# A change to a kernel

A Trainium2 kernel in Tile. Each change is traced through the code before it is run; then its result is given, and at the end why.

## The inputs

From the reference program:

~~~python
D_MODEL = 1024
BATCH = 1
SEQ = 512
DEPTH = 1
RET_HEADS = 8
RET_DK = 64
RET_DV = 128
DN_HEADS = 8
DN_DK = 128
DN_DV = 128
CHUNK = 128
SHORT_CONV = 4
FFN_CONV = 3
D_FF = 2816
ROPE_BASE = 10000.0
EPS = 1e-6
GN_EPS = 1e-5
RET_QK = RET_HEADS * RET_DK
RET_V = RET_HEADS * RET_DV
DN_QK = DN_HEADS * DN_DK
DN_V = DN_HEADS * DN_DV
SPLITS = (RET_QK, RET_QK, RET_V, RET_V, DN_QK, DN_QK, DN_V, DN_V, DN_HEADS, DN_HEADS, D_MODEL, D_MODEL)
D_IN = sum(SPLITS)
DN_CONV_CH = 2 * DN_QK + DN_V
kernel_name = "retention_gated_deltanet_convffn_hybrid"
_drawn_inputs = setup_inputs
def setup_inputs(seed: int = 0) -> dict:
    key = jax.random.key(seed)
    ks = jax.random.split(key, 20)
    f32 = jnp.float32
    nrm = lambda k, shape, s: jax.random.normal(k, shape, f32) * s
    dt = jnp.exp(jax.random.uniform(ks[6], (DEPTH, DN_HEADS), f32, np.log(1e-3), np.log(1e-1)))
    return {
        "x": jax.random.normal(ks[0], (BATCH, SEQ, D_MODEL), f32),
        "g_mix": 1.0 + nrm(ks[1], (DEPTH, D_MODEL), 0.05),
        "w_in": nrm(ks[2], (DEPTH, D_MODEL, D_IN), D_MODEL ** -0.5),
        "ret_norm_g": 1.0 + nrm(ks[3], (DEPTH, RET_V), 0.05),
        "dn_conv_w": nrm(ks[4], (DEPTH, SHORT_CONV, DN_CONV_CH), SHORT_CONV ** -0.5),
        "dn_a_log": jnp.log(jax.random.uniform(ks[5], (DEPTH, DN_HEADS), f32, 1.0, 16.0)),
        "dn_dt_bias": dt + jnp.log(-jnp.expm1(-dt)),
        "dn_norm_g": 1.0 + nrm(ks[7], (DEPTH, DN_DV), 0.05),
        "w_ret_br": nrm(ks[8], (DEPTH, RET_V, D_MODEL), RET_V ** -0.5),
        "w_dn_br": nrm(ks[9], (DEPTH, DN_V, D_MODEL), DN_V ** -0.5),
        "w_o": nrm(ks[10], (DEPTH, D_MODEL, D_MODEL), D_MODEL ** -0.5),
        "g_ffn": 1.0 + nrm(ks[11], (DEPTH, D_MODEL), 0.05),
        "w_up": nrm(ks[12], (DEPTH, D_MODEL, 2 * D_FF), D_MODEL ** -0.5),
        "ffn_conv_w": nrm(ks[13], (DEPTH, FFN_CONV, 2 * D_FF), FFN_CONV ** -0.5),
        "ffn_conv_b": nrm(ks[14], (DEPTH, 2 * D_FF), 0.01),
        "w_down": nrm(ks[15], (DEPTH, D_FF, D_MODEL), D_FF ** -0.5),
        "g_final": 1.0 + nrm(ks[16], (D_MODEL,), 0.05),
    }
def setup_inputs(seed=0):
    import zlib
    import numpy as np
    out = dict(_drawn_inputs(seed))
    spreads = {}
    factors = {'ret_norm_g': 3.634, 'dn_norm_g': 3.374, 'ffn_conv_b': 8.0}
    for name, (base, spread) in spreads.items():
        noise = np.random.default_rng([zlib.crc32(name.encode()), seed]).standard_normal(out[name].shape)
        drawn = base * np.exp(spread * noise) if base else spread * noise
        out[name] = __import__('jax').numpy.asarray(drawn.astype(out[name].dtype))
    for name, factor in factors.items():
        out[name] = (out[name] * factor).astype(out[name].dtype)
    return out
~~~

## The kernel

This version passes the check below. Parts that the changes do not touch are left out, as marked.

~~~python
import heapq
import math
from contextlib import ExitStack
import numpy as np
import concourse.bacc as bacc
import concourse.bass as bass
import concourse.tile as tile
from concourse import bass_utils, mybir
F32 = mybir.dt.float32
F32R = mybir.dt.float32r
AF = mybir.ActivationFunctionType
ALU = mybir.AluOpType
PSUM = bass.MemoryType.PSUM
DRAM = bass.MemoryType.DRAM
P = 128
T = 512
D = 1024
NT = T // P
KT = D // P
H = 8
RDK = 64
DFF = 2816
NF = DFF // P
EPS = 1e-6
GN_EPS = 1e-5
DK_SCALE = 128 ** -0.5
RQ, RK, RV, RG, DQ, DK_, DV_, DZ, DB, GR, GD = (
    0, 512, 1024, 2048, 3072, 4096, 5120, 6144, 7168, 7184, 8208)
P_CW, P_RG, P_DG, P_FW, P_FB, P_BA, P_GM, P_GF, P_N = 0, 96, 104, 105, 237, 281, 409, 417, 425
C_ID, C_U, C_QD, C_VD, C_GC, C_RC, C_RS, C_N = 0, 128, 256, 768, 776, 780, 1036, 1292
NK = NF // 2
HK = KT // 2
OUT, DOWN = 4, 5
INNER = (HK, HK, HK, HK, HK, NK)
OUT_ORDER = (0, 5, 2, 3, 4, 1, 6)
PRODUCTS = (("w11", "B11"), ("w12", "B21"), ("s2", "T2"), ("s1", "T1"), ("s3", "T3"), ("s4", "B22"), ("w22", "T4"))
WD = {"w11": 0, "w12": 1, "w21": 2, "w22": 3}
SUMS = (("s1", "w21", "w22"), ("s3", "w11", "w21"), ("s2", "w11", "s1"), ("s4", "w12", "s2"))
def quarter_blocks(s):
    n = INNER[s]
    order = OUT_ORDER if s == OUT else range(len(PRODUCTS))
    return [("q", s, PRODUCTS[p][0], i, min(2, n - 2 * i)) for p in order for i in range((n + 1) // 2)]
def weight_blocks():
    b = []
# ... lines 45 to 58 left out
BLOCKS = weight_blocks()
PLAIN = [b for b in BLOCKS if b[0] != "q"]
class Order:
    HOP = 0.3
    def __init__(self):
        self.clock = 0.0
        self.free = {}
        self.tasks = []
        self.n = 0
        self.now = None
        self.done = None
    def issue(self, engine, us):
        at = self.clock if self.now is None else self.now
        self.done = self.free[engine] = max(self.free.get(engine, 0.0), at) + us
    def product(self, us):
        self.clock += us
        self.done = self.clock
    def spawn(self, gen, after=0.0):
        self.n += 1
        heapq.heappush(self.tasks, ((self.clock if self.now is None else self.now) + after, self.n, gen))
    def poll(self):
        while self.tasks and self.tasks[0][0] <= self.clock:
            at, _, gen = heapq.heappop(self.tasks)
            self.now, self.done = at, None
            try:
                more = next(gen) or 0.0
                at = (at if self.done is None else self.done + self.HOP) + more
                self.n += 1
                heapq.heappush(self.tasks, (at, self.n, gen))
            except StopIteration:
                pass
            self.now = None
    def hold(self, cond):
        while not cond():
            self.clock = max(self.clock, self.tasks[0][0])
            self.poll()
TABLES = (AF.Exp, AF.Silu, AF.Sigmoid)
class Engine:
    def __init__(self, order, name, engine, cost):
        self.order, self.name, self.engine, self.cost = order, name, engine, cost
        self.table = None
    def __getattr__(self, op):
        f = getattr(self.engine, op)
        def call(out, *args, **kw):
            n = math.prod((args[0] if op == "bn_stats" else out).shape[1:])
            us = self.cost(n) + (0.09 if "accum_out" in kw else 0.0)
            if len(args) > 1 and args[1] in TABLES and args[1] != self.table:
                self.table = args[1]
                us += 1.3
            self.order.issue(self.name, us)
            return f(out, *args, **kw)
        return call
class Products:
    def __init__(self, order, engine):
        self.order, self.engine = order, engine
    def matmul(self, out, lhsT, rhs, start, stop, **kw):
        m = max(lhsT.shape[-1], out.shape[-1])
        if lhsT.dtype == F32R:
            self.order.product(0.0135 + max(256, out.shape[-1]) / 2400)
        else:
            self.order.product(max(2 * m, 4 * out.shape[-1], 64) / 2400)
        self.engine.matmul(out, lhsT, rhs, start=start, stop=stop, **kw)
    def transpose(self, out, in_, identity):
        self.order.product(0.108)
        self.engine.transpose(out, in_, identity)
def body(nc, tc, ctx, io):
    sp = nc.sync
    order = Order()
    spawn, poll, hold = order.spawn, order.poll, order.hold
    vec = Engine(order, "vec", nc.vector, lambda n: 0.08 + 0.00104 * n)
    act = Engine(order, "act", nc.scalar, lambda n: 0.12 + 0.00085 * n)
    pool = Engine(order, "pool", nc.gpsimd, lambda n: 0.3 + 0.001 * n)
    pe = Products(order, nc.tensor)
    const = ctx.enter_context(tc.tile_pool(name="const", bufs=1))
    heap = ctx.enter_context(tc.tile_pool(name="heap", bufs=1))
    wp = ctx.enter_context(tc.tile_pool(name="wp", bufs=1))
    mini = ctx.enter_context(tc.tile_pool(name="mini", bufs=1))
    psp = ctx.enter_context(tc.tile_pool(name="psp", bufs=8, space=PSUM))
    dram = ctx.enter_context(tc.tile_pool(name="dram", bufs=1, space=DRAM))
    mix = ExitStack()
    small = mix.enter_context(tc.tile_pool(name="small", bufs=1))
    late = []
    HEAP, HEAP2, RAWB, WB = 61, 18, 4, 4
    def S(name, dt=F32):
        return heap.tile([P, T], dt, name=name, tag="s", bufs=HEAP)
    def S2(name, dt=F32):
        return late[0].tile([P, T], dt, name=name, tag="s2", bufs=HEAP2)
    def s4(name, n=4, bufs=16):
        return mini.tile([P, n], F32, name=name, tag=f"n{n}", bufs=bufs)
    def PS(name):
        return psp.tile([P, T], F32, name=name, tag="ps")
    def v3(ap, n=4):
        return ap.rearrange("p (n f) -> p n f", n=n)
    def bc(ap, f=P):
        return ap.unsqueeze(2).to_broadcast([ap.shape[0], ap.shape[1], f])
    def ck(n, f=P):
        return slice(n * f, (n + 1) * f)
    PW = 0.6
# ... lines 157 to 159 left out
    def fetch():
        while count["fetch"] < len(BLOCKS) and free[0]:
# ... lines 162 to 166 left out
            raw = wp.tile([P, n], F32, name="wraw", tag="wraw", bufs=RAWB)
            if b[0] == "q":
                sp.dma_start(raw, quarter(b[1], b[2])[:, 1024 * b[3]:1024 * b[3] + n])
            else:
                sp.dma_start(raw, io["w"][count["plain"]])
                count["plain"] += 1
            raws[i] = raw
    sums = {(s, n): dram.tile([P, 512 * INNER[s] + 64], F32, name=f"{n}_{s}") for s in range(DOWN + 1) for n, _, _ in SUMS}
    def quarter(s, name):
        if name not in WD:
            assert (s, name) in made
            return sums[s, name]
        return (io["wd"] if s == DOWN else io["wm"][s])[WD[name]]
    made = set()
    def presum(s, parts):
        n = 512 * INNER[s] // parts
        for add in range(2):
            for name, a, b in SUMS:
                for i in range(parts):
                    c = ck(i, n)
                    kw = dict(accum_op=ALU.add) if add else {}
                    nc.gpsimd.dma_start(sums[s, name][:, c], quarter(s, b if add else a)[:, c],
                                        max_dma_last_dim=2048, **kw)
                    if add and i == parts - 1:
                        made.add((s, name))
                    yield
    def pace():
        tick = const.tile([P, 1], F32, name="tick", tag="tick", bufs=2)
        tock = const.tile([P, 1], F32, name="tock", tag="tock", bufs=2)
        act.copy(tick, ones[:, :1])
        pool.tensor_scalar(tock, tick, 1.0, None, ALU.mult)
    def presums(ss, parts, *times):
        todo = (None for s in ss for _ in presum(s, parts))
        for start, end, n in times:
            for i in range(n):
                while order.clock < start + (end - start) * i / n:
                    yield 0.5
                pace()
                if next(todo, 0) == 0:
                    return
                yield
    def weights():
# ... lines 209 to 211 left out
        count["split"] += 1
        while i not in raws:
            yield 0.3
        raw = raws.pop(i)
        n = raw.shape[1]
        hi = wp.tile([P, n], F32R, name="whi", tag="whi", bufs=WB)
        act.copy(hi, raw)
        yield
        lo = wp.tile([P, n], F32R, name="wlo", tag="wlo", bufs=WB)
# ... lines 221 to 225 left out
    def take(kind):
        i = count["take"]
        count["take"] += 1
        assert BLOCKS[i][0] == kind
        hold(lambda: i in ready)
        hi, lo = ready.pop(i)
        n = 8 if kind == "c" else hi.shape[1] // 512
        return v3(hi, n), v3(lo, n)
    def used():
        spawn(weights(), 0.1)
    def mm3(ps, whi, wlo, xhi, xlo, start, stop):
        pe.matmul(ps, whi, xhi, start=start, stop=False)
        pe.matmul(ps, whi, xlo, start=False, stop=False)
        pe.matmul(ps, wlo, xhi, start=False, stop=stop)
    def dense_c(x, name):
        whi, wlo = take("c")
        ps = PS(name)
        for k in range(KT):
            mm3(ps, whi[:, k], wlo[:, k], x[0][k], x[1][k], k == 0, k == KT - 1)
            poll()
        used()
        return ps
    def dense_c_halves(x, names, ready_half, first=None, order_=(0, 1)):
        ws, pss = [], [PS(n) for n in names]
        for hf in order_:
            c = ck(hf, 256)
            for i, ps in enumerate(pss):
                if hf == order_[0]:
                    ws.append(take("c"))
                for k in range(KT):
                    hold(lambda: ready_half(hf, k))
                    if first and i == 0:
                        first(hf, k)
                    mm3(ps[:, c], ws[i][0][:, k], ws[i][1][:, k], x[0][k][:, c], x[1][k][:, c], k == 0, k == KT - 1)
# ... lines 260 to 262 left out
        return pss
    def dense_r(pss, x, k0=0, nb=4, last=KT, done=None, groups=(range(NT),), tail=1):
        blocks = {}
        parts = [ps if isinstance(ps, list) else [(slice(0, T), ps)] for ps in pss]
        def block(i, ts, part=None):
            if i not in blocks:
                blocks[i] = take("r")
            whi, wlo = blocks[i]
            hold(lambda: all(x(k0 + 2 * i + kk, t) for t in ts for kk in range(2)))
            for t in ts:
                for kk in range(2):
                    k = k0 + 2 * i + kk
                    for c, ps in parts[t] if part is None else (part,):
                        mm3(ps, *x(k, t), whi[:, kk, c], wlo[:, kk, c], k == 0, k == last - 1)
                        poll()
        for ts in groups:
            for i in range(nb - tail):
                block(i, ts)
                if ts is groups[-1]:
                    used()
            for t in ts:
                for n, part in enumerate(parts[t]):
                    for i in range(nb - tail, nb):
                        block(i, (t,), part)
                        if ts is groups[-1] and t == ts[-1] and n == len(parts[t]) - 1:
                            used()
                    spawn(done(t, *part))
    def product(p, opnd, nk, accs, tail=0):
        name = PRODUCTS[p][1]
        nb = (nk + 1) // 2
        blocks = {}
        def block(i, t, c, ps, first):
            if i not in blocks:
                blocks[i] = take("q")
            whi, wlo = blocks[i]
            for kk in range(whi.shape[1]):
                k = 2 * i + kk
                hold(lambda: opnd(name, k, t))
                xhi, xlo = opnd(name, k, t)
                s0, s1 = first and k == 0, k == nk - 1
                pe.matmul(ps, xhi, whi[:, kk, c], start=s0, stop=False, skip_group_check=True)
                pe.matmul(ps, xlo, whi[:, kk, c], start=False, stop=False, skip_group_check=True)
                pe.matmul(ps, xhi, wlo[:, kk, c], start=False, stop=s1, skip_group_check=True)
                poll()
        for i in range(nb - tail):
            for t in range(2):
                for c, ps, first, _ in accs[t]:
                    block(i, t, c, ps, first)
            used()
        for t in range(2):
            for n, (c, ps, first, then) in enumerate(accs[t]):
                for i in range(nb - tail, nb):
                    block(i, t, c, ps, first)
                    if t == 1 and n == len(accs[1]) - 1:
                        used()
                spawn(then, 0.1 if tail else 0.1 + 0.7 * t)
    def by_half(x):
        def get(name, k, t):
            return (name, k) in x and tuple(a[:, ck(t)] for a in x[name, k])
        return get
    def halves(a):
        return a[:, ck(0, 256)], a[:, ck(1, 256)]
    def combine(raw, k, nk, y, z):
        b11, b12 = halves(raw[k])
        b21, b22 = halves(raw[k + nk])
        (t3, t1), (t2, t4) = halves(y), halves(z)
        vec.tensor_tensor(t3, b22, b12, ALU.subtract)
        vec.scalar_tensor_tensor(t2, t3, -1.0, b11, ALU.mult, ALU.subtract)
        vec.tensor_tensor(t1, b11, b12, ALU.subtract)
        vec.scalar_tensor_tensor(t4, t2, -1.0, b21, ALU.mult, ALU.subtract)
    full = slice(0, T)
    cst = const.tile([P, 256], F32, name="cst")
    cst2 = small.tile([P, C_N - 256], F32, name="cst2")
    prm = const.tile([P, P_N], F32, name="prm")
    ident = cst[:, C_ID:C_ID + P]
    umask = cst[:, C_U:C_U + P]
    ones = const.tile([P, P], F32, name="ones")
    vec.memset(ones, 1.0)
    mhalf = const.tile([P, 4], F32, name="mhalf")
    vec.memset(mhalf, -0.5)
    def rsqrt(out, ms):
        pool.tensor_tensor(out, ms, mhalf[:, :out.shape[1]], ALU.pow)
    def load_rows(src, n, S=S):
        g = [S(f"{n}{i}") for i in range(2)]
        for i in range(2):
            sp.dma_start(g[i], src[ck(i, T)].partition_broadcast(P))
        return g
    def row_scale(ssq, out):
        r = s4("rs", 1)
        vec.scalar_tensor_tensor(r, ssq[:, :1], EPS, ssq[:, 1:], ALU.add, ALU.add)
        yield
        rsqrt(out, r)
    def half_ssq(ssq, i, half, junk):
        if i == 0:
            act.activation(junk, half, AF.Square, scale=1.0 / 32.0, accum_out=ssq[:, i:i + 1])
        else:
            vec.scalar_tensor_tensor(junk, half, 1.0 / 1024.0, half, ALU.mult, ALU.mult, accum_out=ssq[:, i:i + 1])
    def split(dst_hi, dst_lo, src, scale=None):
        if scale is None:
            act.copy(dst_hi, src)
            yield
            vec.tensor_tensor(dst_lo, src, dst_hi.bitcast(F32), ALU.subtract)
        else:
            act.activation(dst_hi, src, AF.Identity, scale=scale)
            yield
            vec.scalar_tensor_tensor(dst_lo, src, scale, dst_hi.bitcast(F32), ALU.mult, ALU.subtract)
    def transpose4(src, name):
        pt = PS(name)
        for n in range(NT):
            pe.transpose(pt[:, ck(n)], src[:, ck(n)], ident)
        return pt
    xv = io["x"].rearrange("(t p) d -> t p d", p=P)
    x_in = [[S(f"x{t}{i}") for i in range(2)] for t in range(NT)]
    alog = const.tile([P, H], F32, name="alog")
    dtb = const.tile([P, H], F32, name="dtb")
# ... lines 378 to 394 left out
    order.clock = 0.0
# ... lines 396 to 412 left out
    def fetch_more():
        while "G" not in have:
            yield 0.5
        free[0] += RAWB - 2
        fetch()
        yield
    spawn(fetch_more(), 12.0)
    ba_hi = const.tile([P, 8 * 16], F32R, name="ba_hi")
    ba_lo = const.tile([P, 8 * 16], F32R, name="ba_lo")
# ... lines 422 to 429 left out
    def u_tile(k, t):
        return uhi[k][:, ck(t)], ulo[k][:, ck(t)]
    def u_split(hf, k, pt):
        yield from split(uhi[k][:, ck(hf, 256)], ulo[k][:, ck(hf, 256)], pt, prm[:, P_GM + k:P_GM + k + 1])
        u_ready.add((hf, k))
    def u_half(hf):
        while not (xs_all[2 * hf] and xs_all[2 * hf + 1]):
            yield 0.1
        yield 0.5
# ... lines 439 to 449 left out
    def t48(name):
        return const.tile([P, NT, H], F32, name=name)
    def hn(name):
        return const.tile([P, H, NT], F32, name=name)
    def flat(a):
        return a.rearrange("p h n -> p (h n)")
    beta, G, nG, eG, egl, ekd = (hn(n) for n in ("beta", "G", "nG", "eG", "egl", "ekd"))
    g_dram = dram.tile([32, P], F32, name="g_dram")
    e_dram = dram.tile([32, P], F32, name="e_dram")
    have = set()
    def decays(pba):
        ba_c = const.tile([16, T], F32, name="ba_c")
# ... lines 462 to 466 left out
        ba = const.tile([P, NT, 16], F32, name="ba")
        e = const.tile([P, NT, 16], F32, name="e")
        ea = const.tile([P, H], F32, name="ea")
# ... lines 470 to 487 left out
        vec.tensor_tensor(pl, pl, z, ALU.mult)
        vec.scalar_tensor_tensor(pl, ba[:, :, 8:], 0.0, pl, ALU.max, ALU.add)
        gneg = hn("gneg")
        vec.scalar_tensor_tensor(gneg.rearrange("p h n -> p n h"), pl, -1.0,
                                 ea.unsqueeze(1).to_broadcast([P, NT, H]), ALU.mult, ALU.mult)
        num, den = t48("num"), t48("den")
        vec.scalar_tensor_tensor(num, ba[:, :, :8], 0.0, e[:, :, :8], ALU.is_ge, ALU.max)
        vec.tensor_scalar(den, e[:, :, :8], 1.0, None, ALU.add)
        vec.reciprocal(den, den)
# ... lines 497 to 516 left out
        gt = const.tile([32, 2 * P], F32, name="gt")
        vec.tensor_copy(gt, pgt[:32, :2 * P])
        sp.dma_start(g_dram, gt[:, :P])
        sp.dma_start(e_dram, gt[:, P:])
        have.add("G")
    em, egb = {}, {}
    def row_of(d, h):
        return d[4 * h:4 * h + 4, :].rearrange("n f -> (n f)").partition_broadcast(P)
    def decay_tiles(hs):
        while "G" not in have:
            yield 0.3
        for h in hs:
            spawn(decay_tile(h))
            yield 9.0
    def decay_tile(h):
        gb = S(f"gb{h}")
        sp.dma_start(gb, row_of(g_dram, h))
        yield 6.0 if h < GH else 2.6
        for n in range(NT):
            act.activation(gb[:, ck(n)], gb[:, ck(n)], AF.Abs, bias=nG[:, h, n:n + 1])
        act.activation(gb, gb, AF.Exp, scale=-1.0)
        yield
        em[h] = gb
    def conv_silu(ps, ci, name):
        w = prm[:, P_CW + 4 * ci:P_CW + 4 * ci + 4]
        acc = S(name)
        act.activation(acc, ps, AF.Identity, scale=w[:, 3:4])
        yield
        for j in (2, 1, 0):
            s = 3 - j
            vec.scalar_tensor_tensor(acc[:, s:], ps[:, :T - s], w[:, j:j + 1], acc[:, s:], ALU.mult, ALU.add)
        yield
        act.activation(acc, acc, AF.Silu)
        yield
        return acc
    GH = 4
    NS = GH * NT
    NP = 4 * NS
    tts = [small.tile([P, NT, P], F32, name=f"tt{i}") for i in range(GH)]
    tas = [small.tile([P, NT, 64], F32, name=f"ta{i}") for i in range(2)]
    def clear():
        for tl in tts + tas:
            pool.memset(tl, 0.0)
            yield 3.0
    spawn(clear(), 30.0)
    spawn(presums(range(3), 1, (110.0, 325.0, 24)), 30.0)
    a_dram = [dram.tile([4, GH, NT, 32, 32], F32, name=f"a_dram{g}") for g in range(2)]
    x_dram = [dram.tile([4, GH, NT, 32, 32], F32, name=f"x_dram{g}") for g in range(2)]
    R32 = [ck(b, 32) for b in range(4)]
    heads = [dict(h=h, got=set()) for h in range(H)]
    def k_front(hd, ps):
        h = hd["h"]
# ... lines 569 to 575 left out
        A = hd["A"] = S(f"A{h}")
        ktok = hd["ktok"] = S(f"ktok{h}")
        ssk = s4("ssk")
        for n in range(NT):
            act.activation(A[:, ck(n)], pkt[:, ck(n)], AF.Square, accum_out=ssk[:, n:n + 1])
        while "G" not in have:
            yield 0.3
        for n in range(NT):
# ... lines 584 to 589 left out
        yield
        while h not in em:
            yield 0.3
        c1, c2, s = (mini.tile([P, 4], F32, name=n, tag=n, bufs=10) for n in ("c1", "c2", "sr"))
# ... lines 594 to 598 left out
        yield
        pool.affine_select(v3(em[h]), v3(em[h]), [[0, NT], [1, P]], ALU.is_ge, 0.0, base=0, channel_multiplier=-1)
        hd["c1"], hd["c2"] = c1, c2
        yield
        for b in range(4):
            sp.dma_start(a_dram[h // GH][b, h % GH].rearrange("n i j -> i n j"), v3(A)[R32[b], :, R32[b]])
        hd["got"].add("k")
    def row_decay(h):
        gb = S(f"egb{h}")
        sp.dma_start(gb, row_of(e_dram, h))
        return gb
    def q_front(hd, ps):
# ... lines 611 to 618 left out
        for n in range(NT):
            act.activation(junk[:, ck(n)], pqt[:, ck(n)], AF.Square, accum_out=ssq[:, n:n + 1])
        yield
        vec.tensor_scalar(ssq, ssq, EPS, None, ALU.add)
# ... lines 623 to 626 left out
        rqs = hd["rqs"] = mini.tile([P, 4], F32, name="rqs", tag="rqs", bufs=10)
        vec.tensor_scalar(rqs, rq, DK_SCALE, None, ALU.mult)
        while "k" not in hd["got"]:
            yield 0.3
        if gb is None:
# ... lines 632 to 639 left out
        vec.tensor_tensor(qT, qT, gb, ALU.mult)
        hd["got"].add("q")
    def v_front(hd, ps):
        vT = yield from conv_silu(ps, 16 + hd["h"], f"v{hd['h']}")
        while "k" not in hd["got"]:
            yield 0.3
        yield PW
        pvt = transpose4(vT, "pvt")
        yield
        hd["vtok"] = S(f"vtok{hd['h']}")
        for n in range(NT):
            act.activation(hd["vtok"][:, ck(n)], pvt[:, ck(n)], AF.Identity, scale=hd["c1"][:, n:n + 1])
        hd["got"].add("v")
    def solve(g):
        group = heads[g * GH:(g + 1) * GH]
        while not all("k" in hd["got"] for hd in group):
            yield 0.3
        while g > 0 and not all("o" in hd["got"] for hd in heads[(g - 1) * GH:g * GH]):
            yield 0.3
        sa = [heap.tile([P, 32, 16], F32, name=f"sa{i}", tag="s", bufs=HEAP) for i in range(2)]
        adv = a_dram[g].rearrange("b h n i j -> (b h n) i j")
        for i in range(2):
            sp.dma_start(sa[i][:NP], adv[:, :, ck(i, 16)])
        xx = small.tile([P, 32, 32], F32, name="xx", tag="xx", bufs=1)
        tmp = small.tile([P, 32, 32], F32, name="xtmp", tag="xtmp", bufs=1)
        pool.memset(xx[:NP], 0.0)
        pool.memset(xx.rearrange("p a b -> p (a b)")[:NP, ::33], 1.0)
        yield 6.0
        for j in range(31):
            shp = [NP, j + 1, 31 - j]
            a = sa[j // 16][:NP, j + 1:, j % 16].unsqueeze(1).to_broadcast(shp)
            tv, xv_ = tmp[:NP, :j + 1, j + 1:], xx[:NP, :j + 1, j + 1:]
            vec.tensor_tensor(tv, a, xx[:NP, :j + 1, j:j + 1].to_broadcast(shp), ALU.mult)
            vec.tensor_tensor(xv_, xv_, tv, ALU.subtract)
            yield
        sp.dma_start(x_dram[g].rearrange("b h n i j -> (b h n) (i j)"), xx[:NP].rearrange("p a b -> p (a b)"))
        for i, hd in enumerate(group):
            for b in range(4):
                sp.dma_start(tts[i][R32[b], :, R32[b]], x_dram[g][b, i].rearrange("n j i -> j n i"))
        yield 9.0
        for i, hd in enumerate(group):
            spawn(solve_up(hd, i), i * 4.0)
    def solve_up(hd, i):
        tt, ta, A = tts[i], tas[i % 2], v3(hd["A"])
        R = R32
        while i >= 2 and "up" not in heads[hd["h"] - 2]["got"]:
            yield 0.3
        for b, c in ((0, 0), (1, 1), (2, 0)):
            vec.transpose(ta[R[b], :, ck(c, 32)], tt[R[b], :, R[b]])
        pm = PS("pm0")
        for n in range(NT):
            c = ck(n, 32)
            pe.matmul(pm[:32, c], A[R[1], n, R[0]], tt[R[1], n, R[1]], start=True, stop=True)
            pe.matmul(pm[R[1], c], A[R[3], n, R[2]], tt[R[3], n, R[3]], start=True, stop=True)
        yield
        m1 = S("m1")
        vec.tensor_scalar(m1[R[0], :128], pm[:32, :128], -1.0, None, ALU.mult)
        vec.tensor_scalar(m1[R[2], :128], pm[R[1], :128], -1.0, None, ALU.mult)
        yield PW
        pm = PS("pm1")
        for n in range(NT):
            c = ck(n, 32)
            pe.matmul(pm[:32, c], ta[R[0], n, :32], m1[R[0], c], start=True, stop=True)
            pe.matmul(pm[R[1], c], ta[R[2], n, :32], m1[R[2], c], start=True, stop=True)
        yield
        act.copy(tt[R[0], :, R[1]], v3(pm[:32, :128]))
        act.copy(tt[R[2], :, R[3]], v3(pm[R[1], :128]))
        vec.transpose(ta[R[1], :, :32], v3(pm[:32, :128]))
        yield 0.3
        pm = PS("pm2")
        for n in range(NT):
            pe.matmul(pm[:64, ck(n, 64)], A[64:, n, :64], tt[64:, n, 64:], start=True, stop=True)
        yield
        vec.tensor_scalar(m1[:64, 128:384], pm[:64, :256], -1.0, None, ALU.mult)
        yield 0.3
        pm = PS("pm3")
        for n in range(NT):
            pe.matmul(pm[:64, ck(n, 64)], ta[:64, n], m1[:64, 128 + n * 64:192 + n * 64], start=True, stop=True)
        yield
        act.copy(tt[:64, :, 64:], v3(pm[:64, :256]))
        hd["got"].add("up")
        while not {"q", "v"} <= hd["got"]:
            yield 0.3
        yield 0.3
        yield from scan(hd, i)
    doT = {}
    def scan(hd, i):
# ... lines 727 to 730 left out
        for n in range(NT):
            c = ck(n)
            ps = v3(PS("psc"))
            R = hd["vtok"][:, c]
            if n > 0:
                pe.matmul(ps[:, 0], hd["kT"][:, c], st, start=True, stop=True)
                yield
                R = small.tile([P, P], F32, name="R", tag="R", bufs=5)
                vec.scalar_tensor_tensor(R, ps[:, 0], hd["c2"][:, n:n + 1], hd["vtok"][:, c], ALU.mult, ALU.add)
                yield
            pe.matmul(ps[:, 1], tts[i][:, n], R, start=True, stop=True)
            yield
            vn = small.tile([P, P], F32, name="vn", tag="vn", bufs=5)
# ... lines 744 to 751 left out
            if n < NT - 1:
                sn = small.tile([P, P], F32, name="Sn", tag="Sn", bufs=8)
# ... lines 754 to 768 left out
        vec.tensor_tensor(v3(o), v3(o), bc(r), ALU.mult)
        hd["got"].add("o")
        yield PW
        pt = transpose4(o, "pot")
# ... lines 773 to 776 left out
    def scan_ssq(o, ssq):
        junk = small.tile([P, P], F32, name="junk", tag="junk", bufs=2)
        act.activation(junk, o, AF.Square, accum_out=ssq)
        yield
# ... lines 781 to 787 left out
    def rotary(ps, t, name):
        def hv(a):
            return a.rearrange("p (h c) -> p h c", c=64)
        x, y = S(name), S("roty")
        v, yv = hv(ps), hv(y)
        vec.tensor_tensor(hv(x), v, rc[:, t].unsqueeze(1).to_broadcast([P, 8, 64]), ALU.mult)
        vec.tensor_tensor(yv[:, :, :32], v[:, :, 32:], rs[:, t, :32].unsqueeze(1).to_broadcast([P, 8, 32]), ALU.mult)
        vec.tensor_tensor(yv[:, :, 32:], v[:, :, :32], rs[:, t, 32:].unsqueeze(1).to_broadcast([P, 8, 32]), ALU.mult)
        vec.tensor_tensor(x, x, y, ALU.add)
        return x
    def rq_front(t, _, ps):
        x = rotary(ps, t, "qrot")
        yield PW
        pt = transpose4(x, "prqT")
        yield
        q = S(f"rqT{t}")
        vec.tensor_tensor(q, pt, qdec, ALU.mult)
        rqT[t] = v3(q)
    def rk_front(t, _, ps):
        x = rotary(ps, t, f"krot{t}")
        yield PW
        pt = transpose4(x, "prkT")
        yield
        k = S(f"rkT{t}")
        act.copy(k, pt)
        rkT[t], krot[t] = v3(k), v3(x)
    def rv_front(c):
        def done(t, _, ps):
            v = S(f"rv{t}{c}")
            vec.tensor_tensor(v3(v), v3(ps), bc(vdec[:, 4 * c:4 * c + 4]), ALU.mult)
            rv[t][c] = v
            yield
        return done
# ... lines 821 to 823 left out
    E64 = [ck(e, 64) for e in range(2)]
    def ret_scores(hp):
        pss = [PS("prs") for _ in range(2)]
        for n in range(NT):
            for r, ps in zip(E64, pss):
                pe.matmul(ps[:, ck(n)], rkT[n][r, hp], rqT[n][r, hp], start=True, stop=True)
        yield
        sTs = [S("sT") for _ in range(2)]
        for sT, ps in zip(sTs, pss):
            vec.tensor_tensor(v3(sT), v3(ps), umask.unsqueeze(1).to_broadcast([P, NT, P]), ALU.mult)
        return sTs
    def ret_state(hp):
        sts = states[hp] = [None]
        for n in range(NT - 1):
            pk = PS("pkv")[:, :P]
            for e, r in enumerate(E64):
                vv = rv[n][hp // 2][:, ck(2 * hp % 4 + e)]
                pe.matmul(pk[r], krot[n][:, hp, r], vv, start=True, stop=True)
            yield
            st = small.tile([P, P], F32, name="rS", tag="rS", bufs=7)
            if n == 0:
                vec.tensor_copy(st, pk)
            else:
                vec.tensor_tensor(st, pk, sts[n], ALU.add)
            yield
            act.activation(st, st, AF.Identity, scale=gch[:, hp:hp + 1])
            sts.append(st)
            yield
    def ret_out(hp, sTs):
        pos = [PS("pro") for _ in range(2)]
        for n in range(NT):
            for e, po in enumerate(pos):
                vv = rv[n][hp // 2][:, ck(2 * hp % 4 + e)]
                pe.matmul(po[:, ck(n)], sTs[e][:, ck(n)], vv, start=True, stop=(n == 0))
            for r, po in zip(E64 if n else (), pos):
                pe.matmul(po[:, ck(n)], rqT[n][r, hp], states[hp][n][r], start=False, stop=True)
        yield
        for e, po in enumerate(pos):
            spawn(ret_norm(2 * hp + e, po))
    def ret_norm(h, po):
        st6 = small.tile([P, NT, 6], F32, name="st6", tag="st6", bufs=4)
        mv = small.tile([P, NT, 2], F32, name="mv", tag="mv", bufs=4)
# ... lines 866 to 876 left out
            vec.tensor_scalar(ro[:, ck(n)], po[:, ck(n)], mv[:, n, 0:1], rr[:, n:n + 1], ALU.subtract, ALU.mult)
        normed.append(h)
        yield PW
        pt = transpose4(ro, "proT")
        yield
        d = S(f"roT{h}")
        act.activation(d, pt, AF.Identity, scale=prm[:, P_RG + h:P_RG + h + 1])
        roT[h] = d
    def ret_back():
        while any(a is None for a in (*rqT, *rkT, *(b for a in rv for b in a))):
            yield 0.3
        for hp in range(4):
            sTs = yield from ret_scores(hp)
            yield from ret_state(hp)
            spawn(ret_out(hp, sTs))
            yield 8.0
    pba = PS("pba")
    def ba_part(hf, k):
        c = ck(hf, 256)
        mm3(pba[:16, c], ba_hi[:, k], ba_lo[:, k], uhi[k][:, c], ulo[k][:, c], k == 0, k == KT - 1)
        if hf and k == KT - 1:
            spawn(decays(pba), 0.2)
    spawn(decay_tiles(range(GH)))
    def dn_front(g):
        for hd in heads[g * GH:(g + 1) * GH]:
            fronts = (k_front, q_front, v_front)
            names = ("pk", "pq", "pv")
            if hd["h"] == 0:
                pss = dense_c_halves(u, names[:2], lambda hf, k: (hf, k) in u_ready, ba_part)
                for f, ps in zip(fronts, pss):
                    spawn(f(hd, ps))
                fronts, names = fronts[2:], names[2:]
            for f, n in zip(fronts, names):
                spawn(f(hd, dense_c(u, n)))
        spawn(solve(g))
    dn_front(0)
    for front in (rq_front, rk_front, rv_front(0), rv_front(1)):
        if front is rk_front:
            spawn(decay_tiles(range(GH, H)), 65.0)
        dense_r([PS("pr") for _ in range(NT)], u_tile, done=front)
    spawn(ret_back())
    dn_front(1)
    dd, rr_, uu = ({} for _ in range(3))
    u_opnd, d_opnd, r_opnd = ({} for _ in range(3))
    sums_of = {}
    def combine_c(raw, x, c):
        y, z = S(f"{x}y{c}"), S(f"{x}z{c}")
        combine(raw, c, HK, y, z)
        sums_of[x, c] = y, z
    def gate_out(ps, c, src, raw, x):
        sz = S(f"{x}{c}")
        act.activation(sz, ps, AF.Silu)
        while c not in src:
            yield 0.3
        yield
        vec.tensor_tensor(sz, sz, src.pop(c), ALU.mult)
        raw[c] = sz
        yield
    def u_raw():
        for k in (0, 4, 1, 5, 2, 6, 3, 7):
            uu[k] = S(f"ur{k}")
            pool.tensor_tensor(uu[k], uhi[k].bitcast(F32), ulo[k].bitcast(F32), ALU.add)
            yield 3.0
            if k >= HK:
                combine_c(uu, "u", k - HK)
                yield 1.0
# ... lines 943 to 945 left out
    def parts_of(opnd, names, src):
        hi, lo = S("oh", F32R), S("ol", F32R)
        yield from split(hi, lo, src)
        for (name, k), h, l in zip(names, halves(hi), halves(lo)):
            opnd[name, k] = h, l
    def part_of(opnd, name, k, src):
        hi, lo = halves(S("o", F32R))
        yield from split(hi, lo, src)
        opnd[name, k] = hi, lo
    now = [-1]
    def operands_c(opnd, raw, x, gap, since):
        if raw:
            for c in range(HK):
                while now[0] < since[0] or c not in raw:
                    yield 0.5
                spawn(part_of(opnd, "B11", c, raw[c][:, ck(0, 256)]))
                yield gap
            for c in range(HK):
                while now[0] < since[1] or c + HK not in raw:
                    yield 0.5
                spawn(parts_of(opnd, (("B21", c), ("B22", c)), raw[c + HK]))
                combine_c(raw, x, c)
                yield gap
        names = ("T3", "T1"), ("T2", "T4")
        for n, i in enumerate((1, 0)):
            for c in range(HK):
                while (x, c) not in sums_of or now[0] < since[2 + n]:
                    yield 0.5
                spawn(parts_of(opnd, [(name, c) for name in names[i]], sums_of[x, c][i]))
                yield gap
    def late_sums():
        while "up" not in heads[H - 1]["got"]:
            yield 0.5
        for s in (3, OUT):
            yield from presums((s,), 1, (order.clock, order.clock + 65.0, 8))
    for src, raw, x in ((roT, rr_, "r"), (doT, dd, "d")):
        if x == "d":
# ... lines 983 to 986 left out
    def all_operands():
        yield from operands_c(u_opnd, None, "u", 1.2, (0, 0, 0, 0))
        yield from operands_c(d_opnd, dd, "d", 2.0, (8, 9, 12, 13))
# ... lines 990 to 994 left out
    def o_get(name, k, t):
        return (name, t) in o_opnd and tuple(a[:, ck(k)] for a in o_opnd[name, t])
    def o_split(name, t, src):
        hi, lo = S(f"m{name}", F32R), S(f"m{name}", F32R)
        yield from split(hi, lo, src)
        o_opnd[name, t] = hi, lo
# ... lines 1001 to 1027 left out
    def gate_end(s, t, i, r, ps):
        if ps is None:
            act.activation(r, r, AF.Sigmoid)
        else:
            act.activation(r, ps, AF.Sigmoid, scale=-1.0)
        gates[s][t, i] = r
        yield
    def branch_end(s, t, i, r, ps):
        g = gates[s - 2].pop((t, i))
        if ps is None:
            vec.tensor_tensor(r, r, g, ALU.mult)
        else:
            vec.scalar_tensor_tensor(r, ps, -1.0, g, ALU.mult, ALU.mult)
        if s == 2:
            merged[t, i] = r
            return
        vec.tensor_tensor(r, r, merged.pop((t, i)), ALU.add)
        yield
        yield from m_out(t, i, r)
    def matrix(s, opnd):
        res = {}
        end = branch_end if s >= 2 else gate_end
        def copied(t, i, ps, sign=1.0):
            r = res[t, i] = (S2 if s % 2 else S)(f"res{s}")
            act.activation(r, ps, AF.Identity, scale=sign)
            yield
        def ended(t, i, ps, op):
            r = res.pop((t, i))
            vec.tensor_tensor(r, r, ps, op)
            yield
            yield from end(s, t, i, r, None)
        def only(t, i, ps):
            yield from end(s, t, i, (S2 if s % 2 else S)(f"res{s}"), ps)
        def prod(p, accs, tail=0):
            now[0] = len(PRODUCTS) * s + p
            product(p, by_half(opnd), HK, accs, tail)
        A, C = ([PS("py") for _ in range(2)] for _ in range(2))
# ... lines 1065 to 1067 left out
        E = [PS("py") for _ in range(2)]
# ... lines 1069 to 1075 left out
    late.append(ctx.enter_context(tc.tile_pool(name="heap2", bufs=1, reuse_waits="tile")))
# ... lines 1077 to 1087 left out
    ssqs = [s4("ssq1", 2) for _ in range(NT)]
    def o_into(t, i, ps, op, last=False):
        vec.tensor_tensor(h1[t][i], h1[t][i], ps, op)
        yield
# ... lines 1092 to 1106 left out
    def u2_out(t, k4, xs):
        pt = transpose4(xs, "pt")
        yield
        for kk in range(4):
            k = 4 * k4 + kk
            spawn(u2_split(t, k, pt[:, ck(kk)]))
    def u2_split(t, k, ps):
        yield from split(u2hi[k][:, ck(t)], u2lo[k][:, ck(t)], ps, prm[:, P_GF + k:P_GF + k + 1])
        u2_ready.add((t, k))
    def fourth(t, ps):
        yield from o_into(2 + t, 1, ps, ALU.subtract)
        yield from o_into(2 + t, 0, ps, ALU.add, True)
    def bank():
        return [PS("po") for _ in range(2)]
    A = bank()
    product(0, o_get, HK, [[(full, A[t], True, o_into(t, 0, A[t], ALU.add))] for t in range(2)])
    E = bank()
    product(5, o_get, HK, [[(full, E[t], True, o_into(2 + t, 0, E[t], ALU.add))] for t in range(2)])
    product(2, o_get, HK, [[(full, A[t], False, o_into(2 + t, 0, A[t], ALU.add))] for t in range(2)])
    F = bank()
    product(3, o_get, HK, [[(full, F[t], True, fourth(t, F[t]))] for t in range(2)])
    product(4, o_get, HK, [[(full, A[t], False, o_into(2 + t, 1, A[t], ALU.subtract, True))] for t in range(2)])
    C = bank()
    product(1, o_get, HK, [[(full, C[t], True, o_into(t, 0, C[t], ALU.add, True))] for t in range(2)])
    product(6, o_get, HK, [[(full, A[t], False, o_into(t, 1, A[t], ALU.subtract, True))] for t in range(2)], tail=2)
    u2 = (u2hi, u2lo)
    def ffn_conv(ps, ci):
        w = prm[:, P_FW + 3 * ci:P_FW + 3 * ci + 3]
        acc = S2("acc")
        act.activation(acc, ps, AF.Identity, scale=w[:, 2:3], bias=prm[:, P_FB + ci:P_FB + ci + 1])
        yield
        for j in (1, 0):
            s = 2 - j
            vec.scalar_tensor_tensor(acc[:, s:], ps[:, :T - s], w[:, j:j + 1], acc[:, s:], ALU.mult, ALU.add)
        yield
        return acc
    f_raw, act_raw, parts = {}, {}, {}
    gate = {}
    def operand(name, k, src):
        x = S(f"{name}{k}", F32R)
        hi, lo = x[:, ck(0, 256)], x[:, ck(1, 256)]
        yield from split(hi, lo, src)
        parts[name, k] = hi, lo
    def combine_f(k):
        y, z = S(f"y{k}"), (S2 if k < 9 else S)(f"z{k}")
        combine(f_raw, k, NK, y, z)
        act_raw["T3", k], act_raw["T1", k] = halves(y)
        act_raw["T2", k], act_raw["T4", k] = halves(z)
        act_raw["B21", k], act_raw["B22", k] = halves(f_raw.pop(k + NK))
        del f_raw[k]
    def ffn_a(j, ps):
        a = yield from ffn_conv(ps, j)
        act.activation(a, a, AF.Silu)
        gate[j] = a
        yield
    def ffn_b(j, ps):
        b = yield from ffn_conv(ps, NF + j)
        while j not in gate:
# ... lines 1165 to 1174 left out
    def u2_half(hf, k):
        return (2 * hf, k) in u2_ready and (2 * hf + 1, k) in u2_ready
# ... lines 1177 to 1189 left out
    at = [0]
    def operands():
        for p, (_, name) in enumerate(PRODUCTS):
            if name == "B11":
                continue
            while at[0] < p - 1:
                yield 0.5
            for k in range(NK):
                while (name, k) not in act_raw:
                    yield 0.3
                spawn(operand(name, k, act_raw.pop((name, k))))
                yield 1.2
    spawn(operands())
    def into(t, i, ps, op, c=slice(0, T), last=False):
        hh, n = h1[t][i], i + (c.start > 0)
        vec.tensor_tensor(hh[:, c], hh[:, c], ps, op)
# ... lines 1206 to 1234 left out
    def down(p, accs, tail=0):
        at[0] = p
        product(p, by_half(parts), NK, accs, tail)
    A, C, E = ([PS("pd") for _ in range(2)] for _ in range(3))
# ... lines 1239 to 1242 left out
    def fifth(t):
        yield from into(2 + t, 1, A[t], ALU.subtract, last=True)
        if t == 1:
            yield from into(1, 1, A[1], ALU.subtract)
    down(4, [[(full, A[t], False, fifth(t))] for t in range(2)])
    down(5, [[(full, E[t], False, into(2 + t, 0, E[t], ALU.add, last=True))] for t in range(2)])
    F = [PS("pd") for _ in range(2)]
# ... lines 1250 to 1262 left out
    for hp in range(4):
# ... lines 1264 to 1274 left out
def pack_weights(ws):
    w = np.empty((len(PLAIN), P, D), np.float32)
    for i, b in enumerate(PLAIN):
        if b[0] == "c":
            m = ws[b[1]][:, b[2]:b[2] + P].reshape(KT, P, P)
        else:
            m = ws[b[1]][b[2] * P:(b[2] + 2) * P, b[3]:b[3] + 512].reshape(2, P, 512)
        w[i] = m.transpose(1, 0, 2).reshape(P, D)
    return w
def pack_quarters(w):
    n = w.shape[0] // P // 2
    q = w.reshape(2, n, P, 2, 512).transpose(3, 0, 2, 1, 4)
    return np.ascontiguousarray(q.reshape(4, P, n * 512))
def pack_params(g_mix, g_ffn, dn_conv_w, ret_norm_g, dn_norm_g, ffn_conv_w, ffn_conv_b, w_in):
    p = np.empty((P, P_N), np.float32)
    p[:, P_GM:P_GM + 8] = g_mix.reshape(KT, P).T
    p[:, P_GF:P_GF + 8] = g_ffn.reshape(KT, P).T
    p[:, P_CW:P_CW + 96] = dn_conv_w.T.reshape(24, P, 4).transpose(1, 0, 2).reshape(P, 96)
    p[:, P_RG:P_RG + 8] = ret_norm_g.reshape(8, P).T
    p[:, P_DG] = dn_norm_g
    p[:, P_FW:P_FW + 132] = ffn_conv_w.T.reshape(44, P, 3).transpose(1, 0, 2).reshape(P, 132)
    p[:, P_FB:P_FB + 44] = ffn_conv_b.reshape(44, P).T
    p[:, P_BA:P_BA + P] = w_in[:, DB:DB + 16].reshape(KT, P, 16).transpose(1, 0, 2).reshape(P, P)
    return p
def kernel(**inputs):
# ... lines 1300 to 1315 left out
    io = {k: nc.dram_tensor(k, v.shape, F32, kind="ExternalInput").ap() for k, v in arrays.items()}
    io["out"] = nc.dram_tensor("out", (T, D), F32, kind="ExternalOutput").ap()
# ... lines 1318 to 1325 left out
~~~

## The check

Each version is built for the chip and then run in the instruction-level simulator with its race detector on. The run must end, and the outputs must be finite and agree with the reference within bounds. A version can fail by a data race, a semaphore race, a deadlock, NaN or inf, wrong values, a read of memory that it has not written, or a refusal by the build. The simulator fills memory that was never written with NaN and refuses most reads of bytes that still belong to an earlier tile. Tile gives a tile its slot at its first write; tiles of one tag take their slots in the order in which the code first writes them, while other ready work may be reordered; a deadlock over slots is found when the kernel is built.

## Change 1, to the kernel above

~~~diff
--- before.py
+++ after.py
@@ -12,6 +12,7 @@
 ALU = mybir.AluOpType
 PSUM = bass.MemoryType.PSUM
 DRAM = bass.MemoryType.DRAM
+SBUF = bass.MemoryType.SB
 P = 128
 T = 512
 D = 1024
@@ -93,15 +94,36 @@
             self.clock = max(self.clock, self.tasks[0][0])
             self.poll()
 TABLES = (AF.Exp, AF.Silu, AF.Sigmoid)
+def vec_cost(op, n, ptrs, source):
+    if op == "tensor_scalar" and source == SBUF:
+        return 0.08 + 0.00062 * n
+    return 0.07 + 0.00105 * n + 0.058 * ptrs + (0.125 if op == "transpose" else 0.0)
+def act_cost(op, n, ptrs, source):
+    return 0.09 + 0.00083 * n + 0.055 * ptrs
+def pool_cost(op, n, ptrs, source):
+    if op == "dma_start":
+        return 1.0
+    if op == "tensor_tensor":
+        return 0.43 + 0.147 * n if n <= 4 else 0.3 + 0.0021 * n
+    return 0.2 + 0.0009 * n
 class Engine:
     def __init__(self, order, name, engine, cost):
         self.order, self.name, self.engine, self.cost = order, name, engine, cost
-        self.table = None
+        self.table = self.last = None
     def __getattr__(self, op):
         f = getattr(self.engine, op)
         def call(out, *args, **kw):
+            aps = [a for a in (*args, *kw.values()) if isinstance(a, bass.AP)]
             n = math.prod((args[0] if op == "bn_stats" else out).shape[1:])
-            us = self.cost(n) + (0.09 if "accum_out" in kw else 0.0)
+            if op == "dma_start":
+                aps = []
+            ptrs = sum(a.free_size() == 1 for a in aps) if n > 1 else 0
+            us = self.cost(op, n, ptrs, aps[0].space if aps else None)
+            if "accum_out" in kw:
+                us += 0.09 - 0.055 * (self.name == "act")
+            if self.name == "vec" and any(a.tensor.name == self.last for a in aps):
+                us += 0.125
+            self.last = None if op == "dma_start" else out.tensor.name
             if len(args) > 1 and args[1] in TABLES and args[1] != self.table:
                 self.table = args[1]
                 us += 1.3
@@ -116,7 +138,7 @@
         if lhsT.dtype == F32R:
             self.order.product(0.0135 + max(256, out.shape[-1]) / 2400)
         else:
-            self.order.product(max(2 * m, 4 * out.shape[-1], 64) / 2400)
+            self.order.product(0.0107 + max(2 * m, 4 * out.shape[-1], 64) / 2400)
         self.engine.matmul(out, lhsT, rhs, start=start, stop=stop, **kw)
     def transpose(self, out, in_, identity):
         self.order.product(0.108)
@@ -125,9 +147,9 @@
     sp = nc.sync
     order = Order()
     spawn, poll, hold = order.spawn, order.poll, order.hold
-    vec = Engine(order, "vec", nc.vector, lambda n: 0.08 + 0.00104 * n)
-    act = Engine(order, "act", nc.scalar, lambda n: 0.12 + 0.00085 * n)
-    pool = Engine(order, "pool", nc.gpsimd, lambda n: 0.3 + 0.001 * n)
+    vec = Engine(order, "vec", nc.vector, vec_cost)
+    act = Engine(order, "act", nc.scalar, act_cost)
+    pool = Engine(order, "pool", nc.gpsimd, pool_cost)
     pe = Products(order, nc.tensor)
     const = ctx.enter_context(tc.tile_pool(name="const", bufs=1))
     heap = ctx.enter_context(tc.tile_pool(name="heap", bufs=1))
@@ -185,7 +207,7 @@
                 for i in range(parts):
                     c = ck(i, n)
                     kw = dict(accum_op=ALU.add) if add else {}
-                    nc.gpsimd.dma_start(sums[s, name][:, c], quarter(s, b if add else a)[:, c],
+                    pool.dma_start(sums[s, name][:, c], quarter(s, b if add else a)[:, c],
                                         max_dma_last_dim=2048, **kw)
                     if add and i == parts - 1:
                         made.add((s, name))
@@ -526,8 +548,10 @@
         while "G" not in have:
             yield 0.3
         for h in hs:
+            while h >= GH and "up" not in heads[h - GH]["got"]:
+                yield 0.3
             spawn(decay_tile(h))
-            yield 9.0
+            yield 9.0 if h < GH else 4.0
     def decay_tile(h):
         gb = S(f"gb{h}")
         sp.dma_start(gb, row_of(g_dram, h))
@@ -552,7 +576,8 @@
     GH = 4
     NS = GH * NT
     NP = 4 * NS
-    tts = [small.tile([P, NT, P], F32, name=f"tt{i}") for i in range(GH)]
+    tt_all = small.tile([P, NS, P], F32, name="tt")
+    tts = [tt_all[:, i * NT:(i + 1) * NT] for i in range(GH)]
     tas = [small.tile([P, NT, 64], F32, name=f"ta{i}") for i in range(2)]
     def clear():
         for tl in tts + tas:
@@ -664,7 +689,7 @@
         tmp = small.tile([P, 32, 32], F32, name="xtmp", tag="xtmp", bufs=1)
         pool.memset(xx[:NP], 0.0)
         pool.memset(xx.rearrange("p a b -> p (a b)")[:NP, ::33], 1.0)
-        yield 6.0
+        yield 8.0
         for j in range(31):
             shp = [NP, j + 1, 31 - j]
             a = sa[j // 16][:NP, j + 1:, j % 16].unsqueeze(1).to_broadcast(shp)
@@ -673,10 +698,9 @@
             vec.tensor_tensor(xv_, xv_, tv, ALU.subtract)
             yield
         sp.dma_start(x_dram[g].rearrange("b h n i j -> (b h n) (i j)"), xx[:NP].rearrange("p a b -> p (a b)"))
-        for i, hd in enumerate(group):
-            for b in range(4):
-                sp.dma_start(tts[i][R32[b], :, R32[b]], x_dram[g][b, i].rearrange("n j i -> j n i"))
-        yield 9.0
+        for b in range(4):
+            sp.dma_start(tt_all[R32[b], :, R32[b]], x_dram[g][b].rearrange("h n j i -> j (h n) i"))
+        yield 11.0
         for i, hd in enumerate(group):
             spawn(solve_up(hd, i), i * 4.0)
     def solve_up(hd, i):
@@ -886,6 +910,8 @@
         while any(a is None for a in (*rqT, *rkT, *(b for a in rv for b in a))):
             yield 0.3
         for hp in range(4):
+            while "up" not in heads[hp]["got"]:
+                yield 0.3
             sTs = yield from ret_scores(hp)
             yield from ret_state(hp)
             spawn(ret_out(hp, sTs))
@@ -912,7 +938,7 @@
     dn_front(0)
     for front in (rq_front, rk_front, rv_front(0), rv_front(1)):
         if front is rk_front:
-            spawn(decay_tiles(range(GH, H)), 65.0)
+            spawn(decay_tiles(range(GH, H)), 75.0)
         dense_r([PS("pr") for _ in range(NT)], u_tile, done=front)
     spawn(ret_back())
     dn_front(1)
~~~

### Trace

**Step 1. The hunks in order.**
- `SBUF = bass.MemoryType.SB`: a new constant, read only by `vec_cost`.
- `vec_cost`, `act_cost`, `pool_cost`, `Engine.call`: new host-side time estimates; the wrapper reads `free_size()`, `space` and `tensor.name`.
- `Products.matmul`: 0.0107 more on the clock for matmuls that are not F32R.
- The three `Engine(...)` lines: cost functions replaced.
- `presum`: `nc.gpsimd.dma_start` becomes `pool.dma_start`.
- `decay_tiles`: heads 4 to 7 wait for `"up"` of heads 0 to 3; spacing is 4.0.
- `tt_all`: four [128, 4, 128] tiles become views of one [128, 16, 128] tile in `small`.
- `solve`: 16 tt loads become 4; two delays grow.
- `ret_back`: a wait for `"up"` before each head pair.
- `decay_tiles` for the second group is spawned at 75.0 after the current clock.

**Step 2. Can a cost function alter data?** `call` still ends in `return f(out, *args, **kw)`, with untouched operands. `us` reaches only `order.issue`, which sets `free` and `done`. So the costs change only the order in which generators emit instructions. Tile derives dependencies from the emitted accesses, hence a new order is harmless where a reader cannot be emitted before its writer. Those guards are the `while ... not in` loops and `hold`; the steps below check the ones that changed.

**Step 3. Is the wrapper legal for every call form?** For `pool.dma_start(sums[s, name][:, c], quarter(...)[:, c], max_dma_last_dim=2048, **kw)`, `out.shape[1:]` exists, `aps = []` skips the source test, and `len(args)` is 1, so the table test is skipped. `pool_cost` returns 1.0. The same Pool instruction is issued, and an accumulating DMA stays on GpSimd, as the Trainium skill's DMA page demands. For `vec.memset(ones, 1.0)`, `aps` is empty, the space is None, and `last` becomes the tensor's name. Scalars, enum members and the `affine_select` list are filtered by `isinstance`. Whether every tile object carries `tensor.name`, and whether the member is called `SB`, is a matter of the library; the printed code contradicts neither.

**Step 4. The accumulating DMAs and their sources.** Each sum needs a copy and then an accumulate over the same DRAM bytes. `for add in range(2)` emits four copies and then four accumulates. With `parts` 1, column slice 0 of `s1` is written at add=0 and added to at add=1, both on one dram tile. Tile orders the pair by its semaphore, which is the wait that page asks for. The source of `s2` at add=1 is `s1`; `made.add` ran two positions earlier, so `quarter`'s assert holds.

Could fetches overtake the sums? `presums(range(3), 1, (110.0, 325.0, 24))` has exactly 3·2·4 = 24 DMAs. Slot i is due at 110 + 8.96·i. `s2` of matrix 0 is index 6, about 164. The printed fronts alone take 22 `dense_c` at 24·0.227 = 5.4 µs and head 0's two products in halves, about 130 together, and four `dense_r` at 96·0.227 = 21.8, about 87. The gate projections follow before matrix 0, so the margin is large. Each issue now adds about 1 µs plus HOP, below the slot spacing; a slot that has slipped is taken at once, since its time test is already false.

**Step 5. `late_sums` and the deadline for matrix 3 and OUT.** It starts at `"up"` of head 7 and runs two spans of 65 µs. Head 7's `"up"` needs `solve(1)`, which needs all `"k"` of group 1 and all `"o"` of group 0. The new delay on em[4..7] lies before `"up"` of group 0, earlier than `"o"`, so it adds little to that chain; `solve` grows by 4 µs per group. Parts of `fetch` and `matrix` are left out, so the margin cannot be formed exactly, but nothing printed closes the gap.

**Step 6. Do the two new waits form a cycle?** `decay_tiles`, h=4, waits for `"up"` of head 0; h=7 for head 3. `"up"` of head i is added in `solve_up` before `while not {"q", "v"} <= hd["got"]`. It needs `solve(0)`: four `"k"` of group 0, whose em come from the first `decay_tiles(range(GH))`, where `h >= GH` is false. In `solve_up`, i=2 waits for head 0 and i=3 for head 1. Nothing in group 0 reads em[4..7]. In `ret_back`, hp 0..3 waits on heads 0..3, and no printed line in the group-0 chain awaits `roT` or `normed`. The graph is acyclic. `hold` advances to `tasks[0][0]`, and each of these loops yields 0.3, so time always moves on.

**Step 7. Could later emission exhaust the 61 heap slots or 8 banks?** Estimated: k3 is ready near 75; 31 iterations at about 1.05 µs plus delays of 8 and 11 put `"up"` of head 0 near 135 to 150. The `dn_front(1)` fronts begin near 155 to 165. So the em wait mostly ends before k_front of head 4 asks for it, and the first gb tile is allocated no earlier than before: four tiles, 4 µs apart once the gates are open. For `ret_back`, 20 tiles (`rqT`, `rkT`, `krot`, `rv`) are live already, and the wait for head 0 is over or nearly so when it starts. The wait comes before `ret_scores`, so no bank or sT tile is held across it. The total of live slots is not formable with scan and q_front left out; the printed delays lengthen few lifetimes.

**Step 8. The merged tt tile: shapes and indices.** `tts[i] = tt_all[:, i * NT:(i + 1) * NT]` gives [128, 4, 128], at 0:4, 4:8, 8:12, 12:16. All uses index as before: `tt[R[b], :, R[b]]`, `tts[i][:, n]`, `tt[64:, n, 64:]`. Bytes per partition are 16·128·4 = 8192, equal to 4·2048.

The load: `x_dram[g][b]` is [4, 4, 32, 32]; "h n j i -> j (h n) i" has h step 4096 and n step 1024, so (h n) merges into 16 at step 1024. The destination `tt_all[R32[b], :, R32[b]]` is [32, 16, 32], partitions only in dim 0. For h=2, n=3 the middle index is 11, which is `tts[2][:, 3]`, as needed. The old source "n j i -> j n i" for fixed h reads the same elements. Four loads, b=0..3, cover disjoint partitions. Each runs 512 contiguous 128-byte pieces, far below the descriptor limit.

**Step 9. Are zeros still beneath the solved blocks?** `clear` memsets each view and both `tas`, starting at 30 with 3.0 between, ending near 55. The first tt load follows solver iteration 30, past 110. Off-diagonal bytes never loaded therefore hold 0.0, and the diagonal loads overwrite zeros rather than the reverse. `memset` on a view is an ordinary SBUF write by Pool, 512 elements.

**Step 10. Reuse by group 1.** `solve(1)` first waits for all `"o"` of heads 0..3. Each `"o"` is added after that head's scan matmuls on `tts[i]` were emitted, so the four new loads follow every old reader in emission, and Tile places the write-after-read waits. Merging four tiles can only widen dependencies between heads, all of which point backwards in emission.

**Step 11. Weighing.** No data hazard, illegal operand or stale read has appeared. The riskiest new access is the [32, 16, 32] load into `tt_all`; it is closed by the mergeable (h n) strides and by the `"o"` wait. What remains is slot deadlock or a `made` assert from the re-timed emission, and an attribute name in the wrapper. The forecast is a pass.

Verdict before the run: it passes the check (chance of passing: 83 in 100).

### Result

The version deadlocked.

~~~text
DeadlockException: Deadlock detected!
Tile wraw_2517 (needed by I-2518, InstDMACopy from kernel.py::193) is waiting for a slot of tag 'wraw' (without tag= or offset=, a tile's tag is its name) of pool 'wp' (bufs=4); all of that tag's slots are held by wraw_1913, wraw_1952, wraw_2034, wraw_2194.
Tile sT_2188 (needed by I-2190, InstTensorTensor from kernel.py::131) is waiting for a slot of tag 's' of pool 'heap' (bufs=61); all of that tag's slots are held by A3_1175, gb0_706, gb1_808, gb2_905, gb3_1014, gb4_2143, k0_529, k1_642, k2_848, k3_1081, krot0_1606, krot1_1618, krot2_1634, ktok0_631, ktok1_746, ktok2_973, ktok3_1176, m1_2072, m1_2130, o0_2068, q0_531, q1_695, q2_918, q3_1137, rkT0_1671, rkT1_1691, rkT2_1707, rkT3_1729, rqT0_1469, rqT1_1485, rqT2_1498, rqT3_1522, rv00_1814, rv01_2032, rv10_1824, rv11_2066, rv20_1839, rv21_2096, rv30_1853, rv31_2149, sT_2187, uhi0_154, uhi1_155,  [cut]
If the tiles on a line above must be live at the same time, raise bufs= for their tag or give some of them another tag.
  line 1344, in kernel: with tile.TileContext(nc) as tc:
~~~

## Trying a fix

The heap line says that `sT_2188`, the second score tile of `ret_scores(0)`, finds all 61 slots of tag `s` taken. The list is cut after `uhi1_155`. What is printed includes `k`, `q`, `ktok` and `gb` of heads 0 to 3, the retention tiles, `o0_2068`, two `m1` tiles and already `gb4_2143`. So head 0 is in its scan and has returned nothing, while group 1's decay row and the retention scores both draw slots. The change gates both on `"up"`, which `solve_up` adds before `scan`: it shows that `A` and `m1` are finished, not the head's five long-lived tiles. The re-costed solver and its longer delays likely moved the scan into this window. `wraw_2517`, with bufs=4, likely stalls behind it. A repair must admit new tiles only after a scan; `"o"`, which `solve(1)` already awaits, marks that at both places.

~~~diff
--- before.py
+++ after.py
@@ -549,5 +549,5 @@
             yield 0.3
         for h in hs:
-            while h >= GH and "up" not in heads[h - GH]["got"]:
+            while h >= GH and "o" not in heads[h - GH]["got"]:
                 yield 0.3
             spawn(decay_tile(h))
@@ -911,5 +911,5 @@
             yield 0.3
         for hp in range(4):
-            while "up" not in heads[hp]["got"]:
+            while "o" not in heads[hp]["got"]:
                 yield 0.3
             sTs = yield from ret_scores(hp)
~~~

With `"o"` emitted, head 0's `k`, `q`, `ktok`, `vtok` and `gb` have no later printed reader, so five slots can return before `gb4` and the two `sT` tiles ask. No cycle is visible: `solve(1)` already depends on group 0 reaching `"o"`. The new risk is that retention starts later, so its roughly 19 live tiles overlap more of group 1's fronts, where the count again comes close to 61. That makes this somewhat better than even. Chance of passing: 57 in 100.

The patched version passed the check.

The run confirms that both deadlock lines vanish; each hunk alone is unproven, and nothing ran on a chip. The patch cures the fault. It gives up the overlap of head `hp`'s scan with retention pair `hp`; the scans of later heads may still overlap it. "has returned nothing" is false: `A0` to `A2` are absent from the list. "must admit" is too strong: the run excludes no other gate. Two causes said "likely" rest on left-out lines. The fronts of `dn_front(1)` still draw from `HEAP` ungated.

## Why change 1 failed

The rule is that the tiles of one tag which must live together have to fit its slots, in the order in which the code first writes them. It comes from the check's statement on tags together with the message. Before the change the same `S("sT")` lines waited only for the retention operands, and for no head of group 0. Only the emission timing of that kernel protected them. If the numbers in the tile names follow emission, head 0 had passed `"up"` by `o0_2068`, before the last retention operand, `rv31_2149`. The new wait in `ret_back` was then already open when it was reached and held nothing back. Whether the wait in `decay_tiles` ever held cannot be read from the message; it did let `gb4_2143` in while head 0's tiles were live.

On a chip. The build stops while the instructions are being ordered, so no program exists and nothing reaches a chip.

The trace in hindsight. Step 2 was already too wide: "a new order is harmless where a reader cannot be emitted before its writer" leaves out the slots, which a new order can exhaust with every reader after its writer. Step 7 is where the trace went wrong. "The total of live slots is not formable" and "the printed delays lengthen few lifetimes" dismissed the question that decided the case. It noted that "the wait for head 0 is over or nearly so", but took an open wait as reassurance.

A lower bound could have been estimated before the run, taking `q`, `ktok` and `gb` as still needed by left-out lines: 16 normalized input tiles, 19 retention tiles with later reads, and four each of `k`, `q`, `ktok`, `vtok` and `gb` make 55. That leaves six places. In the message `A3`, two `m1`, `o0`, `gb4` and `sT_2187` hold them, and `sT_2188` is the seventh to ask; the 18 names that are cut off are inferred to be the rest of the 55. The 20 in step 7 also counted `krot3`, which `range(NT - 1)` never reads.

Step 6 proved only that the generators' waits form no cycle; slot waits are a separate graph. The patched version keeps the 61 slots and moves both gates behind a scan, where that estimate falls by a head's five tiles.

To carry over. When a change retimes emission or gates it on a flag, add up the tiles of a shared tag live at that flag, and check that the flag comes after the last reads that must free slots. An acyclic set of generator waits does not exclude a cycle through slots.
